# A change to a kernel

A Trainium2 kernel in Tile. Each change is traced through the code before it is run; then its result is given, and at the end why.

## The inputs

From the reference program:

~~~python
D_MODEL = 1024
BATCH = 1
SEQ = 256
DEPTH = 1
CHUNK = 64
D_POOL = D_MODEL // 2
POOL_WINDOWS = (2, 4, 8, 16)
POOL_GROUPS = len(POOL_WINDOWS)
POOL_GROUP_DIM = D_POOL // POOL_GROUPS
D_CONV = D_MODEL // 2
CONV_WIDTH = 3
D_IN = D_POOL + 3 * D_CONV + 2 * D_MODEL
N_KEYS = 128
N_EXPERTS = N_KEYS * N_KEYS
PEER_HEADS = 8
PEER_QUERY_DIM = 256
PEER_HALF = PEER_QUERY_DIM // 2
PEER_TOPK = 16
PEER_TOKEN_BLOCK = 128
RMS_EPS = 1e-6
DEPTH_2 = 2
N_A_LAYERS = DEPTH_2 // 2
N_B_LAYERS = DEPTH_2 - N_A_LAYERS
MEM_LEN = 256
MEM_HEADS = 4
MEM_HEAD_DIM = 64
MEM_W = MEM_HEADS * MEM_HEAD_DIM
MIX_W = D_MODEL
MAIN_W = MIX_W - MEM_W
GLA_HEADS = 4
GLA_DV = MAIN_W // GLA_HEADS
GLA_DK = GLA_DV // 2
GLA_RANK = 16
GLA_GATE_NORM = 16.0
GLA_CHUNK = 16
NSA_HEADS = 12
NSA_GROUPS = 4
NSA_HEAD_DIM = MAIN_W // NSA_HEADS
NSA_REP = NSA_HEADS // NSA_GROUPS
CMP_BLOCK = 32
CMP_STRIDE = 16
CMP_HIDDEN = 128
SEL_BLOCK = 64
SEL_TOPK = 16
WINDOW = 512
Q_BLOCK = 64
REL_BUCKETS = 32
def setup_inputs(seed=0):
    out = dict(first_inputs(seed))
    for name, value in second_inputs(seed + 1).items():
        if name != "x":
            out[name + "_2"] = value
    return out
def setup_inputs(seed=0):
    import zlib
    import numpy as np
    out = dict(_drawn_inputs(seed))
    spreads = {}
    factors = {'pool_scale': 3.101,
     'norm_mix_2': 5.157,
     'norm_mem_2': 8.0,
     'norm_ffn_2': 4.96,
     'conv_b_2': 8.0,
     'gla_b_gate_2': 8.0,
     'gla_out_norm_2': 8.0,
     'kv_norm_2': 8.0,
     'cmp_pos_2': 20.031,
     'cmp_b1_2': 200.0,
     'cmp_b2_2': 200.0,
     'final_norm_2': 22.917,
     'rel_bias_2': 3.903}
    for name, (base, spread) in spreads.items():
        noise = np.random.default_rng([zlib.crc32(name.encode()), seed]).standard_normal(out[name].shape)
        drawn = base * np.exp(spread * noise) if base else spread * noise
        out[name] = jnp.asarray(drawn.astype(out[name].dtype))
    for name, factor in factors.items():
        out[name] = (out[name] * factor).astype(out[name].dtype)
    return out
~~~

## The kernel

This version passes the check below. Parts that the changes do not touch are left out, as marked.

~~~python
import numpy as np
from contextlib import ExitStack
import concourse.bass as bass
import concourse.tile as tile
from concourse import mybir
from concourse.masks import make_identity
F32 = mybir.dt.float32
F32R = mybir.dt.float32r
U32 = mybir.dt.uint32
AF = mybir.ActivationFunctionType
OP = mybir.AluOpType
AX = mybir.AxisListType
# ... lines 13 to 23 left out
def bucket(d):
    d = np.maximum(d, 0)
    big = 16 + (np.log(np.maximum(d, 1).astype(np.float32) / np.float32(16))
                / np.float32(np.log(8.0)) * np.float32(16)).astype(np.int32)
    return np.where(d < 16, d, np.minimum(big, 31))
# ... lines 29 to 47 left out
def layout(I):
    I = {k: np.asarray(v) for k, v in I.items()}
# ... lines 50 to 96 left out
    P["nsa_q"] = cols(qp)
    P["nsa_g"] = cols(z[:, 768:804], 36)
    P["nsa_mq"] = cols(z[:, 804:])
    z = I["w_kv_shared_2"].reshape(1024, 6, 256)
    P["kv_f"] = cols(np.concatenate([z[:, 0], z[:, 1], z[:, 2], z[:, 4]], 1))
    P["kv_t"] = np.concatenate([z[:, 3], z[:, 5]], 1).reshape(4, 2, 128, 512).transpose(0, 2, 1, 3).reshape(4, 128, 1024)
# ... lines 103 to 130 left out
def operand(pool, n=2, tag=None, bufs=None):
    def make(nm):
        return [pool.tile([128, 4, T], F32R, name=nm, tag=tag or nm, bufs=bufs) for _ in range(n)]
    return Pair(make("xh"), make("xl"))
class Flow:
    def __init__(self, k, srcs):
        self.k, self.srcs = k, srcs
        self.raw, self.hl, self.c = [], [], 0
# ... lines 139 to 141 left out
            raw = self.k.wr.tile([128, 1024], F32, name="raw")
# ... lines 143 to 145 left out
    def high(self, n):
        while len(self.hl) < min(n, len(self.srcs)):
# ... lines 148 to 150 left out
            hi = self.k.wh.tile([128, 1024], F32R, name="whi", bufs=4)
# ... lines 152 to 173 left out
    def pe(self, d, *fs):
        self.mms.setdefault(self.t + d, []).extend(fs)
# ... lines 176 to 219 left out
    def chain(self, d, *fs):
        for i, f in enumerate(fs):
            self.at(d + i, f)
class K:
    def __init__(self, ctx, tc, A, srcs):
        self.ctx, self.tc, self.nc, self.A = ctx, tc, tc.nc, A
        nc = self.nc
        self.const = ctx.enter_context(tc.tile_pool(name="const", bufs=1, side="left"))
        self.wr = ctx.enter_context(tc.tile_pool(name="wr", bufs=3, side="left"))
        self.wh = ctx.enter_context(tc.tile_pool(name="wh", bufs=3, side="left"))
        self.xop = ctx.enter_context(tc.tile_pool(name="xop", bufs=2, side="left"))
        self.ps = ctx.enter_context(tc.tile_pool(name="ps", bufs=4, space=PSUM))
        self.pa = ctx.enter_context(tc.tile_pool(name="pa", bufs=1, space=PSUM))
# ... lines 233 to 244 left out
        self.flow = Flow(self, srcs)
# ... lines 246 to 249 left out
        return self.ps.tile(shape, F32, name="bank")
# ... lines 251 to 257 left out
    def unit(self, out, X, n=128, part=slice(0, 8), order=range(8)):
# ... lines 259 to 264 left out
    def linear(self, X, then, n=128, m=2, order=range(8)):
        ps = self.bank([128, 2, T])
        for i in range(m):
            self.flow.tick(self.unit(ps[0:n, i], X, n, order=order), *([lambda: then(ps)] if i == m - 1 else []))
    def halved(self, X, then, n=128, m=2):
        ps = self.bank([128, 2, T])
        for i in range(m):
            one, two = (self.unit(ps[0:n, i], X, n, slice(j, j + 4)) for j in (0, 4))
            self.flow.halves(one, two, *([lambda: then(ps)] if i == m - 1 else []))
# ... lines 274 to 297 left out
        ps = self.bank([128, 2, T])
# ... lines 299 to 304 left out
        ps = self.bank([128, 4, 128])
# ... lines 306 to 308 left out
    def take_x(self):
        self.xs = ExitStack()
        self.xp = self.xs.enter_context(self.tc.tile_pool(name="xres", bufs=1, side="left"))
# ... lines 312 to 330 left out
class Enter:
    def __init__(self, k, x, pool, X=None, gain=None):
        self.k, self.x, self.X, self.gain = k, x, X, gain
# ... lines 334 to 369 left out
    def project(self, Y, order=range(8)):
        for i in range(4):
            self.k.linear(Y, lambda ps, i=i: self.piece(i, ps), order=order)
# ... lines 373 to 377 left out
def block1(k, x):
    tc, nc, A, flow = k.tc, k.nc, k.A, k.flow
    with ExitStack() as st:
        p = st.enter_context(tc.tile_pool(name="b1", bufs=1, side="right"))
        w = st.enter_context(tc.tile_pool(name="b1w", bufs=2, side="right"))
        X = operand(k.xop)
# ... lines 384 to 415 left out
        rb = bc(r, 2)
        W0 = 16
        def zpool(i):
            return lambda ps: nc.vector.tensor_mul(zp[:, i:i + 2, W0:], ps, rb)
        for i in (0, 2):
            k.linear(X, zpool(i))
# ... lines 422 to 445 left out
        def conv_in(i):
            return lambda ps: nc.vector.tensor_mul(up[:, i:i + 2, 2:], ps, rb)
        for i in (0, 2):
            k.linear(X, conv_in(i))
# ... lines 450 to 456 left out
        def gate_in(i):
            def f(ps):
                t = w.tile([128, 2, T], F32, name="tv")
                nc.vector.tensor_mul(t, ps, rb)
# ... lines 461 to 465 left out
        for i in (0, 2):
            k.linear(X, gate_in(i))
        ch = operand(p, 1, "ch", 2)
        def conv_out(i):
            def f(ps):
                t = w.tile([128, 2, T], F32, name="tv")
                nc.vector.tensor_mul(t, ps, rb)
# ... lines 473 to 476 left out
        for i in (0, 2):
            k.linear(X, conv_out(i))
        ga = p.tile([128, 8, T], F32, name="ga")
        gb = p.tile([128, 8, T], F32, name="gb")
        def sig(g, i):
            def f(ps):
                s = slice(i, i + 2)
                nc.vector.tensor_mul(g[:, s], ps, rb)
                flow.at(0, lambda: nc.scalar.activation(g[:, s], g[:, s], AF.Sigmoid))
            return f
        for g in (ga, gb):
            for i in range(0, 8, 2):
                k.linear(X, sig(g, i))
# ... lines 490 to 526 left out
def peer(k, x, acc):
    tc, nc, A = k.tc, k.nc, k.A
    S = k.flow
    with ExitStack() as st:
        s12 = ExitStack()
        pA = st.enter_context(tc.tile_pool(name="pA", bufs=4, side="right"))
        p1 = s12.enter_context(tc.tile_pool(name="pe1", bufs=1, side="right"))
        p2 = s12.enter_context(tc.tile_pool(name="pe2", bufs=2, side="right"))
        qs = pA.tile([128, 8192], F32, name="A")
# ... lines 536 to 538 left out
        st_ = pA.tile([128, 8192], F32, name="A")
        sc = st_[:, 0:4096].rearrange("p (a b c) -> p a b c", a=2, b=16)
        tmp = st_[:, 4096:].rearrange("p (a b t) -> p a b t", a=2, b=8)
        X = operand(k.xop)
# ... lines 543 to 548 left out
        po = ohs.enter_context(tc.tile_pool(name="oh", bufs=8, side="left"))
# ... lines 550 to 601 left out
        def weigh():
# ... lines 603 to 608 left out
            def two():
# ... lines 610 to 613 left out
                def turn_():
                    for a in range(2):
                        for i, t in enumerate((sel[:, a, 0], sel[:, a, 1], g[:, 8 * a:8 * a + 8])):
# ... lines 617 to 629 left out
        def gate(t0):
            o2 = po.tile([128, GT, 128], F32, name="o2", bufs=2)
# ... lines 632 to 666 left out
                act.append(pA.tile([128, 32, T], F32, name="A"))
# ... lines 668 to 701 left out
        ps = None
# ... lines 703 to 764 left out
        mem = Mem(k, k.xp)
# ... lines 766 to 771 left out
        for i in range(127):
            if i % 4 == 1 and i + 3 < 128:
                S.at(0, lambda i=i: split(i + 3))
            if i == 36:
                mt = pA.tile([128, 8192], F32, name="A")
                part = lambda n: mt[:, n * 2048:(n + 1) * 2048].rearrange("p (a t) -> p a t", a=8)
                S.at(0, lambda: mem.load(part(0)))
            if 44 <= i < 48:
                S.at(0, lambda i=i: mem.square(part(1), i - 44))
            if i == 52:
                S.at(0, lambda: mem.stat(part(1)))
            if i == 68:
                M = mem.operand(pA, "A", 8192)
            if 70 <= i < 86 and i % 2 == 0:
                S.at(0, lambda i=i: mem.split(0, M, (i - 70) // 2))
# ... lines 787 to 791 left out
        mem.keys(0, M)
        mem.values(0, M)
        la.first()
        return xt, mem, la
def mem_sources(A, i):
    return [A[f"w_mk{i}"][b] for b in range(2)] + [A[f"w_mv{i}"][b] for b in range(2)]
class Mem:
    def __init__(self, k, pool):
        self.k = k
        self.r = pool.tile([128, T], F32, name="memr")
        self.rT = pool.tile([128, 2], F32, name="memrT")
        self.kT = [pool.tile([128, 2, T], F32, name=f"kT{i}") for i in range(2)]
        self.v = [pool.tile([128, 2, T], F32, name=f"mv{i}") for i in range(2)]
    def load(self, x):
        self.x = x
        self.k.nc.gpsimd.dma_start(x, self.k.A["memT"])
    def square(self, sq, i):
        self.k.nc.scalar.activation(sq[:, 2 * i:2 * i + 2], self.x[:, 2 * i:2 * i + 2], AF.Square)
    def stat(self, sq):
        self.k.fold(sq)
        self.k.statistics(sq[:, 0], self.r, rT=self.rT)
    def operand(self, pool, tag, n):
        t = pool.tile([128, n], F32R, name="M", tag=tag)
        h = [t[:, i * 1024:(i + 1) * 1024].rearrange("p (a t) -> p a t", a=4) for i in range(4)]
        return Pair(h[0:2], h[2:4])
    def split(self, i, M, j):
        self.k.split_scaled(M.hi(j), M.lo(j), self.x[:, j], self.k.v(f"norm_mem_2{i}", j))
    def keys(self, i, M):
        k = self.k
        k.linear(M, lambda ps: k.nc.vector.tensor_mul(self.kT[i], ps, bc(self.r, 2)))
    def values(self, i, M):
        k = self.k
        ps = k.bank([128, 2, T])
        for b in range(2):
            def f(hi, lo, b=b):
                for kt in range(4):
                    s = slice(kt * 256, (kt + 1) * 256)
                    for m in range(2):
                        c = slice(m * 128, (m + 1) * 128)
                        kk = 4 * b + kt
                        k.mm3(ps[:, m], M.hi(kk)[:, c], M.lo(kk)[:, c], hi[:, s], lo[:, s], kk == 0 and m == 0, kk == 7, skip=True)
            k.flow.tick(f)
        def out():
            for m in range(2):
                k.nc.scalar.activation(self.v[i][:, m], ps[:, m], AF.Copy, scale=self.rT[:, m:m + 1])
        k.flow.at(0, out)
class MemAttend:
    def __init__(self, k, p, mq, mem, i, Y, tag):
        nc = k.nc
        self.k, self.p, self.mq, self.Y = k, p, mq, Y
        self.kb = p.tile([128, 2, 2, T], F32, name="kb", tag=tag, bufs=2)
        self.vp = p.tile([128, 2, 4, 128], F32, name="vp", tag=tag, bufs=2)
        nc.gpsimd.memset(self.kb, 0.0)
        nc.gpsimd.memset(self.vp, 0.0)
        for j in range(2):
            c = slice(64 * j, 64 * j + 64)
            nc.gpsimd.tensor_copy(self.kb[c, :, j], mem.kT[i][c])
# ... lines 849 to 857 stand in the diff
        i = 2 * a + b
        ps = k.bank([128, 2, T])
        nc.tensor.matmul(ps, self.mq[:, b, ta], self.kb[:, b], start=True, stop=True)
        pr = self.p.tile([128, 2, T], F32, name="mp", bufs=2)
        pT = self.p.tile([128, 2, 2, 128], F32, name="mpT", bufs=2)
        mx, sm = self.mx[:, i], self.sm[:, i]
        def ex():
            nc.vector.tensor_reduce(mx, ps, axis=AX.X, op=OP.max, negate=True)
            nc.vector.tensor_scalar(mx, mx, 0.125, None, op0=OP.mult)
            for j in range(2):
                nc.scalar.activation(pr[:, j], ps[:, j], AF.Exp, bias=mx[:, j:j + 1], scale=0.125, accum_out=sm[:, j:j + 1])
            flow.at(0, scale)
        def scale():
            nc.vector.reciprocal(sm, sm)
            for j in range(2):
                nc.vector.tensor_scalar(pr[:, j], pr[:, j], sm[:, j:j + 1], None, op0=OP.mult)
            flow.now(turns)
        def turns():
            pt = k.bank([128, 2, 2, 128])
            for j in range(2):
                for m in range(2):
                    nc.tensor.transpose(pt[:, j, m], pr[:, j, m * 128:(m + 1) * 128], k.ident)
            def out():
                nc.scalar.activation(pT, pt, AF.Copy)
                flow.now(product)
            flow.at(0, out)
        def product():
            o = k.bank([128, 512])[:, 0:128]
            for j in range(2):
                for m in range(2):
                    nc.tensor.matmul(o, self.vp[:, m, 2 * b + j], pT[:, j, m], start=j + m == 0, stop=j + m == 2)
            flow.at(0, lambda: k.split(self.Y().hi(6 + b)[:, ta], self.Y().lo(6 + b)[:, ta], o))
        flow.at(0, ex)
def turn(k, X, main, i):
    nc = k.nc
    ps = k.bank([128, 2, T])
    for j in range(2):
        for a in range(2):
            nc.tensor.transpose(ps[:, j, a * 128:(a + 1) * 128], main[:, a, (i + j) * 128:(i + j + 1) * 128], k.ident)
    return lambda: k.split(X.hi2(i), X.lo2(i), ps)
def layer_a_sources(A):
    s = [A["gla_q0"][0]] + [A["gla_q"][i] for i in range(3)] + [A["gla_k"][i] for i in range(4)]
    s += [A["gla_v"][i] for i in range(8)] + [A["gla_mq"][i] for i in range(2)] + [A["gla_g"][i] for i in range(8)]
    return s + mem_sources(A, 1) + [A["w_o0"][i] for i in range(8)]
LV = (5, 6, 8, 10, 12, 14, 15, 16)
LQ = (6, 7, 9, 11, 13, 15, 16, 18)
LK = (6, 7, 9, 11, 13, 15, 17, 19)
LG = ((6, 7), (7, 8), (8, 9), (10, 11), (12, 13), (14, 15), (16, 17), (18, 18), (19,))
LO = 20
class PrepA:
    def __init__(self, k, acc, sq, tmp):
        nc, flow = k.nc, k.flow
# ... lines 910 to 915 left out
        self.X = operand(k.xop)
# ... lines 917 to 938 left out
    def means(self):
        k = self.k
        self.ps = k.bank([128, 2, T])
        for i, s in enumerate((self.sq[:, 0], self.s2[:, 0])):
# ... lines 943 to 950 left out
def layer_a(k, x, mem, prep):
    tc, nc, A, flow = k.tc, k.nc, k.A, k.flow
    X = prep.X
    with ExitStack() as st:
        p = st.enter_context(tc.tile_pool(name="la", bufs=1, side="right"))
# ... lines 956 to 959 left out
        E = [p.tile([128, 4, T], F32, name="E", bufs=8) for i in range(8)]
# ... lines 961 to 964 left out
        mq = p.tile([128, 2, T], F32, name="mq")
# ... lines 966 to 969 left out
        on = p.tile([128, 192], F32, name="on")
# ... lines 971 to 992 left out
        flow.at(4, lambda: mem.load(work))
# ... lines 994 to 1051 left out
        ssq = p.tile([128, 2, 4], F32, name="ssq")
        junk = p.tile([128, 192], F32, name="junk", bufs=2)
        def outputs(a):
            pss = [k.bank([128, 512]) for b in range(2)]
            o = [pss[h // 2][:, (h % 2) * 192:(h % 2 + 1) * 192] for h in range(4)]
            for h in range(4):
                c = slice(h * 192, (h + 1) * 192)
                if a == 1:
                    nc.tensor.matmul(o[h], S[2][:, h], v[:, 0, c], start=True, stop=False)
                nc.tensor.matmul(o[h], S[a][:, h], v[:, a, c], start=a == 0, stop=True)
            def sums():
                for h in range(4):
                    j = p.tile([128, 192], F32, name="junk", bufs=2)
                    nc.scalar.activation(j, o[h], AF.Square, accum_out=ssq[:, a, h:h + 1])
                k.rstd(ssq[:, a], ssq[:, a], 1.0 / 192)
            def scale():
                for h in range(4):
                    nc.vector.scalar_tensor_tensor(main[:, a, h * 192:(h + 1) * 192], o[h], ssq[:, a, h:h + 1], on, op0=OP.mult, op1=OP.mult)
                if a == 0:
                    flow.now(lambda: outputs(1))
            flow.at(0, sums)
            flow.at(1, scale)
        flow.pe(LO, lambda: outputs(0))
        for l, d in enumerate(LV):
            flow.at(d, lambda l=l: level(l))
        for l, d in enumerate(LQ):
            flow.at(d, lambda l=l: times_q(l))
        for l, d in enumerate(LK):
            flow.at(d, lambda l=l: times_k(l))
        for l, d in enumerate(LG):
            for a, t in enumerate(d):
                flow.pe(t, lambda l=l - 1, a=a + (l == 8): gram(l, a))
        flow.at(1, low_rank)
        flow.at(1, lambda: heads(q, rq, 0)(prep.q01))
        flow.tick(k.unit(prep.q23[0:96, 1], X, 96), lambda: heads(q, rq, 2)(prep.q23))
        k.linear(X, heads(kk, r, 0), 96)
        k.linear(X, heads(kk, r, 2), 96)
        def tokens(t, func, then=None):
            acc = k.accs([128, 512])
            acc = [[acc[2 * a + b][:, 0:384] for b in range(2)] for a in range(2)]
            def out():
                for a in range(2):
                    for b in range(2):
                        nc.scalar.activation(t[:, a, b * 384:(b + 1) * 384], acc[a][b], func, scale=rT[:, a:a + 1])
                if then:
                    then()
            k.token_major(acc, X, 768, 384, out)
        tokens(v, AF.Copy)
        box = {}
        def Y():
            if "Y" not in box:
                box["Y"] = operand(p, 2, "E", 8)
# ... lines 1104 to 1110 stand in the diff
        def finish():
            for a in range(2):
                nc.vector.tensor_mul(main[:, a], main[:, a], g[:, a])
            flow.now(lambda: turns((0, 2)))
            flow.pe(0, lambda: turns((4,)))
        def turns(js):
            for j in js:
                flow.at(0, turn(k, Y(), main, j))
        tokens(g, AF.Silu, lambda: flow.at(0, finish))
        mem.keys(1, M)
        mem.values(1, M)
        X = operand(k.xop)
        Enter(k, x, p, X, "norm_ffn_20").project(Y())
        flow.tick()
        return X
def ffn_sources(A, i):
    s = []
    for j in range(25):
        if j < 22:
            s += [A[f"w_up{i}"][j], A[f"w_up{i}"][22 + j]]
        if j >= 3:
            s.append(A[f"w_dn{i}"][j - 3])
    return s
def ffn(k, x, X, li, out=None, extra=None):
    tc, nc, A, flow = k.tc, k.nc, k.A, k.flow
    with ExitStack() as st:
        p = st.enter_context(tc.tile_pool(name="ff", bufs=1, side="right"))
        w = st.enter_context(tc.tile_pool(name="ffw", bufs=3, side="right"))
        rb = bc(k.r, 2)
        us = [p.tile([128, 2, 2 + T], F32, name=f"u{i}") for i in range(3)]
        for u in us:
            nc.gpsimd.memset(u[:, :, 0:2], 0.0)
        acc = k.accs([128, 2, T])
        k.statistics(k.sum[:, 0], k.r)
        if extra:
            extra(p)
        if out is not None:
            fn = p.tile([128, 1024], F32, name="fn")
            nc.gpsimd.dma_start(fn, A["fnorm"].to_broadcast([128, 1024]))
            accb = [[acc[2 * a + b].rearrange("p a t -> p (a t)") for b in range(2)] for a in range(2)]
            def residual(a):
                for j in range(8):
                    nc.tensor.matmul(accb[a][j // 4][:, (j % 4) * 128:(j % 4 + 1) * 128], x[:, j, a * 128:(a + 1) * 128], k.ident,
                                     start=j % 4 == 0, stop=False, skip_group_check=True)
            flow.at(0, lambda: residual(0))
            flow.at(1, lambda: residual(1))
        F = {}
        junk = p.tile([128, 1], F32, name="junk")
        def up(j):
            def product(ps):
                u = us[j % 3]
                if j == 21:
                    for b in range(2):
                        nc.vector.tensor_mul(u[:, b, 2:], ps[:, b], k.r)
                else:
                    nc.vector.tensor_mul(u[:, :, 2:], ps, rb)
                c = w.tile([128, 2, T], F32, name="c")
                def first():
                    for b in range(2):
                        i = 22 * b + j
                        nc.scalar.activation(c[:, b], u[:, b, 0:T], AF.Identity, bias=k.v(f"conv_b_2{li}", i), scale=k.v(f"conv_w_2{li}0", i))
                def taps():
                    for t in (1, 2):
                        for b in range(2):
                            nc.vector.scalar_tensor_tensor(c[:, b], u[:, b, t:T + t], k.v(f"conv_w_2{li}{t}", 22 * b + j), c[:, b], op0=OP.mult, op1=OP.add)
                def gate():
                    nc.scalar.activation(c[:, 0], c[:, 0], AF.Silu)
                    nc.vector.tensor_mul(c[:, 0], c[:, 0], c[:, 1])
                def cut():
                    F[j] = w.tile([128, T], F32R, name="fh", bufs=5), w.tile([128, T], F32R, name="fl", bufs=5)
                    k.split(*F[j], c[:, 0])
                if j < 21:
                    flow.chain(0, first, taps, gate, cut)
                else:
                    for s in (first, taps, gate, cut):
                        s()
                    nc.scalar.activation(junk, k.eps, AF.Sqrt)
            k.linear(X, product if j < 21 else lambda ps: flow.late(-1, lambda: product(ps)))
        def down(js, ws):
            if out is None:
                for n in range(8):
                    s = slice(n * 128, (n + 1) * 128)
                    for j, (hi, lo) in zip(js, ws):
                        k.mm3(acc[n // 2][:, n % 2], hi[:, s], lo[:, s], *F[j], j == 0 and n % 2 == 0, j == 21, skip=True)
                return
            for a in range(2):
                c = slice(a * 128, (a + 1) * 128)
                for j, (hi, lo) in zip(js, ws):
                    for b in range(2):
                        s = slice(b * 512, (b + 1) * 512)
                        k.mm3(accb[a][b], F[j][0][:, c], F[j][1][:, c], hi[:, s], lo[:, s], False, j == 21, skip=True)
        for j in range(23):
            if j < 22:
                up(j)
            if j >= 3:
                flow.tick(lambda hi, lo: down([j - 3], [(hi, lo)]))
        flow.both(lambda *ws: down([20, 21], ws))
        if out is None:
            return acc
        for a in range(2):
            s2 = p.tile([128, 4], F32, name="s2", bufs=2)
            y = p.tile([128, 2, 512], F32, name="y", bufs=2)
            for b in range(2):
                nc.scalar.activation(y[:, b], accb[a][b], AF.Square, accum_out=s2[:, b:b + 1])
            nc.vector.tensor_add(s2[:, 2:3], s2[:, 0:1], s2[:, 1:2])
            k.rstd(s2[:, 3:4], s2[:, 2:3], 1.0 / D)
# ... lines 1217 to 1229 stand in the diff
    def __init__(self, k, p, dr):
        self.k = k
        self.bias = p.tile([128, 12, 256], F32, name="bias")
        self.bcm = p.tile([128, 2, 3, 4, 32], F32, name="bcm")
        self.cm = p.tile([128, 2, 32], F32, name="cm")
        self.Fd = dr.tile([12, 384], F32, name="Fd")
        self.Gd = dr.tile([512, 12], F32, name="Gd")
    def start(self, p):
        k, nc, A = self.k, self.k.nc, self.k.A
        self.ce = p.tile([33, 896], F32, name="ce")
        self.tb = p.tile([33, 12], F32, name="tb")
        self.flip = p.tile([128, 128], F32, name="flip")
        self.F = p.tile([12, 384], F32, name="F")
        self.hk = p.tile([128, 12, 256], F32, name="hk")
        self.G = p.tile([128, 4, 12], F32, name="G")
        self.hc = p.tile([128, 2, 15, 12], F32, name="hc")
        nc.gpsimd.dma_start(self.ce, A["c_e"])
        nc.gpsimd.memset(self.tb, 1.0)
        nc.gpsimd.dma_start(self.tb[0:32], A["rel"])
        nc.gpsimd.dma_start(self.flip, A["c_flip"])
        nc.gpsimd.dma_start(self.cm.rearrange("p a n -> p (a n)"), A["c_cmask"])
        nc.gpsimd.memset(self.bcm, -1.0e30)
        k.flow.pe(6, self.table)
        k.flow.pe(8, self.coarse)
        for i in range(6):
            k.flow.pe(40 + 2 * i, lambda i=i: self.flips(i))
    def table(self):
        k, nc = self.k, self.k.nc
        ps = k.bank([128, 512])
        nc.tensor.matmul(ps[0:12, 0:384], self.tb, self.ce[:, 0:384], start=True, stop=True)
        def out():
            nc.scalar.activation(self.F, ps[0:12, 0:384], AF.Copy)
            nc.gpsimd.dma_start(self.Fd, self.F)
            fa = self.Fd[:]
            nc.gpsimd.dma_start(self.hk, bass.AP(tensor=fa.tensor, offset=fa.offset, ap=[[1, 128], [384, 12], [1, 256]]))
        k.flow.at(0, out)
    def flips(self, i):
        k, nc = self.k, self.k.nc
        ps = k.bank([128, 2, T])
        for j in range(2):
            nc.tensor.matmul(ps[:, j], self.flip, self.hk[:, 2 * i + j], start=True, stop=True)
        k.flow.at(0, lambda: nc.scalar.activation(self.bias[:, 2 * i:2 * i + 2], ps, AF.Copy))
    def coarse(self):
        k, nc = self.k, self.k.nc
        ps = k.bank([128, 512])
        for m in range(4):
            s = slice(384 + m * 128, 384 + (m + 1) * 128)
            nc.tensor.matmul(ps[:, m * 12:(m + 1) * 12], self.ce[:, s], self.tb, start=True, stop=True)
        def out():
            nc.scalar.activation(self.G, ps[:, 0:48].rearrange("p (m h) -> p m h", m=4), AF.Copy)
            nc.gpsimd.dma_start(self.Gd.rearrange("(m p) h -> p m h", p=128), self.G)
            ga = self.Gd[:]
            for a in range(2):
                nc.gpsimd.dma_start(self.hc[:, a], bass.AP(tensor=ga.tensor, offset=ga.offset + (1 + 128 * a) * 12, ap=[[12, 128], [192, 15], [1, 12]]))
                v = self.hc[:, a].rearrange("p n (u v r) -> p r u v n", u=2, v=2)
                for rr in range(3):
                    nc.gpsimd.tensor_copy(self.bcm[:, a, rr].rearrange("p (v u) n -> p u v n", v=2)[:, :, :, 0:15], v[:, rr])
        k.flow.at(0, out)
def layer_b(k, x, acc, mem, sta):
    tc, nc, A, flow = k.tc, k.nc, k.A, k.flow
    with ExitStack() as st:
        p = st.enter_context(tc.tile_pool(name="lb", bufs=1, side="right"))
        X = operand(k.xop)
        Z = operand(p, 2, "Z", 4)
        en = Enter(k, x, p, X, "kv_norm_2")
        r, rq = k.r, p.tile([128, T], F32, name="rq")
        rT = p.tile([128, 2], F32, name="rT")
        rb = bc(r, 2)
        for i in range(4):
            en.absorb(i, acc[i])
            en.gains(i)
            if i:
                en.lows(i - 1)
        en.lows(3)
        flow.finish()
        for i in range(4):
            en.square(i)
            en.add(i)
# ... lines 1308 to 1314 stand in the diff
        w2v = p.tile([128, 64], F32, name="w2v")
        b2v = p.tile([128, 64], F32, name="b2v")
        for i in range(2):
            nc.gpsimd.dma_start(w1[i].rearrange("p a b -> p (a b)"), A[f"cmp_w1{i}"])
            nc.gpsimd.dma_start(cp[i], A[f"cmp_pos{i}"])
        nc.gpsimd.dma_start(w2k, A["cmp_w2k"])
        nc.gpsimd.dma_start(b2k, A["cmp_b2k"])
        nc.gpsimd.dma_start(w2v, A["cmp_w2v"])
        nc.gpsimd.dma_start(b2v, A["cmp_b2v"].to_broadcast([128, 64]))
        kcb = p.tile([128, 2, 2, 32], F32, name="kcb")
        nc.gpsimd.memset(kcb, 0.0)
        vbd = p.tile([128, 4, 64], F32, name="vbd")
        nc.gpsimd.memset(vbd, 0.0)
        fl = p.tile([128, 16, 4, 16], F32, name="fl")
        hd = p.tile([128, 2, 4, 32], F32, name="hd")
        he = p.tile([128, 4, 16], F32, name="he")
        nc.gpsimd.memset(fl, 0.0)
        nc.gpsimd.memset(hd, 0.0)
        kc2 = [p.tile([128, 2, T], F32, name=f"kc{i}") for i in range(2)]
        pr = p.tile([128, 4, T], F32, name="pr")
        def compress(i):
            for h in range(2):
                s = kc2[i][64 * h:64 * h + 64]
                nc.gpsimd.dma_start(pr[0:64, h::2], s)
                nc.gpsimd.dma_start(pr[64:128, h::2, 0:T - 1], s[:, :, 1:])
            def position():
                src = pr.rearrange("p g (n c s) -> p c g n s", c=8, s=2)
                for j in range(2):
                    c = slice(8 * j, 8 * j + 8)
                    blk = src[:, :, :, 14 + j::-1, 0] if j == 0 else src[:, :, :, 15:0:-1, 0]
                    nc.vector.tensor_tensor(fl[:, c, :, 0:15], blk, cp[i][:, c, None, None].to_broadcast([128, 8, 4, 15]), op=OP.add)
                flow.pe(0, first)
            def first():
                ps = k.bank([128, 512])
                for c in range(16):
                    nc.tensor.matmul(ps[:, 0:64], w1[i][:, c], fl[:, c].rearrange("p g n -> p (g n)"), start=c == 0, stop=c == 15)
                def hidden():
                    nc.scalar.activation(hd[:, i, :, 0:16], ps[:, 0:64].rearrange("p (g n) -> p g n", g=4), AF.Silu,
                                         bias=k.v(f"cmp_b1_2{i}", 0), scale=1.0)
                    flow.now(second)
                flow.at(0, hidden)
            def second():
                ps = k.bank([128, 512])
                hf = hd[:, i].rearrange("p g n -> p (g n)")
                if i == 0:
                    nc.tensor.matmul(ps[:, 0:128], w2k, hf, start=True, stop=True)
                    def out():
                        for u in range(2):
                            c = slice(64 * u, 64 * u + 64)
                            v = ps[c, 0:128].rearrange("p (v u n) -> p u v n", v=2, u=2)[:, u]
                            nc.vector.tensor_scalar(kcb[c, :, u], v, b2k[c], None, op0=OP.add)
                    flow.at(0, out)
                else:
                    nc.tensor.matmul(ps[:, 0:64], hf, w2v, start=True, stop=True)
                    def out():
                        for g in range(4):
                            s = slice(32 * g, 32 * g + 32)
                            nc.vector.tensor_add(vbd[s, g], ps[s, 0:64], b2v[s])
                    flow.at(0, out)
            flow.at(1, position)
# ... lines 1375 to 1385 left out
        mq = p.tile([128, 2, T], F32, name="mq")
# ... lines 1387 to 1412 left out
        def arrived(i, n=1):
            left[i] = left.get(i, 0) + n
            if left[i] == 6:
                flow.at(0, lambda: k.split(Y().hi(i), Y().lo(i), st2[i // 2][0][:, i % 2]))
        def group(a, br, i):
            n = 128 * (a + 1)
            ta = slice(a * 128, (a + 1) * 128)
            vi, rr = i // 3, i % 3
            ps = k.bank([128, 2, n])
            nc.tensor.matmul(ps, q[:, i, ta], kb[br - 1][:, vi, :, 0:n], start=True, stop=True)
            sc = p.tile([128, 512], F32, name="sc", bufs=4)
            scv = sc[:, 0:2 * n].rearrange("p (h n) -> p h n", h=2)
            mx = p.tile([128, 2], F32, name="mx", bufs=3)
            sm = sums[:, br - 1, a, i]
            def add():
                nc.vector.tensor_tensor(scv, ps, sta.bias.rearrange("p (u i) t -> p u i t", u=2)[:, :, i, 256 - n:], op=OP.add)
                nc.vector.tensor_reduce(mx, scv, axis=AX.X, op=OP.max, negate=True)
            def ex():
                for u in range(2):
                    nc.scalar.activation(scv[:, u], scv[:, u], AF.Exp, bias=mx[:, u:u + 1], scale=1.0, accum_out=sm[:, u:u + 1])
            def scale():
                nc.vector.reciprocal(sm, sm)
                nc.vector.tensor_tensor(sm, sm, gv[:, a, br, vi, rr], op=OP.mult)
                for u in range(2):
                    nc.vector.tensor_scalar(scv[:, u], scv[:, u], sm[:, u:u + 1], None, op0=OP.mult)
                flow.now(turns)
            def turns():
                pt = k.bank([128, 2, n])
                for u in range(2):
                    for m in range(a + 1):
                        cc = slice(m * 128, (m + 1) * 128)
                        nc.tensor.transpose(pt[:, u, cc], scv[:, u, cc], k.ident)
                def out():
                    pT = p.tile([128, 512], F32, name="pT", bufs=2)
                    pv = pT[:, 0:2 * n].rearrange("p (h n) -> p h n", h=2)
                    nc.scalar.activation(pv, pt, AF.Copy)
                    flow.now(lambda: product(pv))
                flow.at(0, out)
            def product(pv):
                for u in range(2):
                    for m in range(a + 1):
                        accumulate(i, a, vp[br - 1][:, m, 2 * vi + u], pv[:, u, m * 128:(m + 1) * 128])
                arrived(i)
            flow.chain(0, add, ex, scale)
        def compressed(a):
            ta = slice(a * 128, (a + 1) * 128)
            ps = k.bank([128, 6, 2, 32])
            for i in range(6):
                nc.tensor.matmul(ps[:, i], q[:, i, ta], kcb[:, i // 3], start=True, stop=True)
            pc = p.tile([128, 3, 4, 32], F32, name="pc", bufs=2)
            mx = p.tile([128, 3, 4], F32, name="cmx", bufs=2)
            sm = p.tile([128, 3, 4], F32, name="csm", bufs=2)
            pT = p.tile([128, 3, 128], F32, name="pcT", bufs=2)
            def add():
                for vi in range(2):
                    s = slice(2 * vi, 2 * vi + 2)
                    nc.vector.tensor_add(pc[:, :, s], ps[:, 3 * vi:3 * vi + 3], sta.bcm[:, a, :, s])
                nc.vector.reduce_max(mx, pc, axis=AX.X)
                nc.vector.tensor_tensor(pc, pc, mx[:, :, :, None].to_broadcast([128, 3, 4, 32]), op=OP.subtract)
            def ex():
                nc.scalar.activation(pc, pc, AF.Exp)
            def mask():
                nc.vector.tensor_mul(pc.rearrange("p r g n -> p (r g) n"), pc.rearrange("p r g n -> p (r g) n"), bc(sta.cm[:, a], 12))
                nc.vector.reduce_sum(sm, pc, axis=AX.X)
                nc.vector.tensor_scalar(sm, sm, 1e-30, None, op0=OP.max)
                nc.vector.reciprocal(sm, sm)
                for vi in range(2):
                    s = sm[:, :, 2 * vi:2 * vi + 2]
                    nc.vector.tensor_tensor(s, s, gv[:, a, 0, vi], op=OP.mult)
                nc.vector.tensor_tensor(pc, pc, sm[:, :, :, None].to_broadcast([128, 3, 4, 32]), op=OP.mult)
                flow.now(turns)
            def turns():
                pt = k.bank([128, 4, 128])
                for rr in range(3):
                    nc.tensor.transpose(pt[:, rr], pc[:, rr].rearrange("p g n -> p (g n)"), k.ident)
                def out():
                    nc.scalar.activation(pT, pt[:, 0:3], AF.Copy)
                    flow.now(product)
                flow.at(0, out)
            def product():
                for i in range(6):
                    accumulate(i, a, vbd[:, 2 * (i // 3):2 * (i // 3) + 2].rearrange("p g d -> p (g d)"), pT[:, i % 3])
                    arrived(i)
            flow.chain(0, add, ex, mask)
        gs = p.tile([36, T], F32, name="gs")
        def gates(ps):
            nc.vector.tensor_mul(gs, ps[0:36, 0], r[0:36])
            nc.scalar.activation(gs, gs, AF.Exp, scale=-1.0)
            nc.vector.tensor_scalar(gs, gs, 1.0, None, op0=OP.add)
            nc.vector.reciprocal(gs, gs)
            flow.now(gates_turn)
        def gates_turn():
            ps = k.bank([128, 2, T])
            for a in range(2):
                nc.tensor.transpose(ps[:, a, 0:36], gs[:, a * 128:(a + 1) * 128], k.ident[0:36, 0:36])
            flow.at(0, lambda: nc.vector.tensor_copy(gt, ps[:, :, 0:36]))
# ... lines 1509 to 1516 stand in the diff
            for i, d in enumerate(ds):
                flow.pe(d, lambda br=br, a=a, i=i: group(a, br, i))
        for a in range(2):
            flow.pe(COMP + a, lambda a=a: compressed(a))
# ... lines 1521 to 1535 stand in the diff
        flow.tick()
        return X
def whole(tc, A, out):
    with ExitStack() as ctx:
        srcs = block1_sources(A) + peer_sources(A) + mem_sources(A, 0) + layer_a_sources(A)
        srcs += ffn_sources(A, 0) + layer_b_sources(A) + ffn_sources(A, 1)
        with tc.manual_schedule():
            k = K(ctx, tc, A, srcs)
            x = k.take_x()
            acc = block1(k, x)
            x, mem, prep = peer(k, x, acc)
            X = layer_a(k, x, mem, prep)
            with tc.tile_pool(name="sta", bufs=1, side="right") as ps, tc.tile_pool(name="std", bufs=1, space=bass.MemoryType.DRAM) as pd:
                sta = Static(k, ps, pd)
                acc = ffn(k, x, X, 0, None, sta.start)
                X = layer_b(k, x, acc, mem, sta)
            ffn(k, x, X, 1, out)
            assert k.flow.done()
            k.xs.close()
def kernel(**inputs):
    import concourse.bacc as bacc
    from concourse.bass_utils import run_bass_kernel_spmd
    nc = bacc.Bacc("TRN2", target_bir_lowering=False, num_devices=1)
    arrays, A = {}, {}
    for name, a in layout(inputs).items():
        arrays[f"in_{name}_dram"] = a
        A[name] = nc.dram_tensor(f"in_{name}_dram", a.shape, mybir.dt.from_np(a.dtype), kind="ExternalInput").ap()
    out = nc.dram_tensor("out_0_dram", (T, D), F32, kind="ExternalOutput").ap()
    with tile.TileContext(nc) as tc:
        whole(tc, A, out)
    r = run_bass_kernel_spmd(nc, [arrays], core_ids=[0])
    return r.results[0]["out_0_dram"].reshape(1, T, D)
~~~

## The check

Each version is built for the chip and then run in the instruction-level simulator with its race detector on. The run must end, and the outputs must be finite and agree with the reference within bounds. A version can fail by a data race, a semaphore race, a deadlock, NaN or inf, wrong values, a read of memory that it has not written, or a refusal by the build. The simulator fills memory that was never written with NaN and refuses most reads of bytes that still belong to an earlier tile. Tile gives a tile its slot at its first write; tiles of one tag take their slots in the order in which the code first writes them, while other ready work may be reordered; a deadlock over slots is found when the kernel is built.

## Change 1, to the kernel above

~~~diff
--- before.py
+++ after.py
@@ -849,9 +849,9 @@
             nc.gpsimd.tensor_copy(self.vp[:, :, j::2, c], mem.v[i].rearrange("p m (h d) -> p m h d", h=4)[:, :, j::2])
         self.sm = p.tile([128, 4, 2], F32, name="msum")
         self.mx = p.tile([128, 4, 2], F32, name="mmx")
-    def start(self, d, gap=1):
-        for i in range(4):
-            self.k.flow.pe(d + gap * i, lambda i=i: self.group(i // 2, i % 2))
+    def start(self, ds):
+        for i, d in enumerate(ds):
+            self.k.flow.pe(d, lambda i=i: self.group(i // 2, i % 2))
     def group(self, a, b):
         k, nc, flow = self.k, self.k.nc, self.k.flow
         ta = slice(a * 128, (a + 1) * 128)
@@ -1104,7 +1104,7 @@
             return box["Y"]
         ma = MemAttend(k, p, mq, mem, 0, Y, "kv")
         k.linear(X, lambda ps: nc.vector.tensor_mul(mq, ps, bc(r, 2)))
-        ma.start(1, 2)
+        ma.start(range(1, 9, 2))
         M = operand(p, 2, "E", 8)
         for j in range(8):
             flow.at(j, lambda j=j: mem.split(1, M, j))
@@ -1217,13 +1217,13 @@
             for b in range(2):
                 nc.vector.scalar_tensor_tensor(y[:, b], accb[a][b], s2[:, 3:4], fn[:, b * 512:(b + 1) * 512], op0=OP.mult, op1=OP.mult)
                 nc.sync.dma_start(out[a * 128:(a + 1) * 128, b * 512:(b + 1) * 512], y[:, b])
-PAIRS = {(1, 0): range(0, 12, 2), (1, 1): range(1, 12, 2), (2, 1): range(14, 26, 2), (2, 0): range(15, 26, 2)}
-COMP = 12
-MEMB = (17, 2)
-LASTB = 31
+PAIRS = {(1, 0): range(0, 12, 2), (1, 1): range(1, 12, 2), (2, 1): range(12, 24, 2), (2, 0): range(13, 24, 2)}
+COMP = 25
+MEMB = (24, 27, 28, 29)
+LASTB = 34
 def layer_b_sources(A):
-    s = [A["kv_f"][i] for i in (4, 5)] + [A["kv_t"][i] for i in range(4)] + [A["kv_f"][i] for i in range(4)]
-    s += [A["nsa_g"][0]] + [A["nsa_q"][i] for i in range(6)] + [A["kv_f"][i] for i in (6, 7)]
+    s = [A["kv_f"][i] for i in (4, 5)] + [A["kv_t"][i] for i in range(4)] + [A["nsa_g"][0]]
+    s += [A["nsa_q"][i] for i in range(6)] + [A["kv_f"][i] for i in (6, 7, 0, 1, 2, 3)]
     s += [A["nsa_mq"][i] for i in range(2)]
     return s + [A["w_o1"][i] for i in range(8)]
 class Static:
@@ -1308,7 +1308,7 @@
         k.statistics(k.sum[:, 0], r, more=[lambda: nc.vector.tensor_scalar(rq, r, 0.125, None, op0=OP.mult)], rT=rT)
         for j in range(8):
             flow.late(1 + j // 2, lambda j=j: k.split_scaled(Z.hi(j), Z.lo(j), x[:, j], k.v("norm_mix_21", j)))
-        w1 = [p.tile([128, 16, 128], F32, name="w1", tag="big", bufs=2) for i in range(2)]
+        w1 = [p.tile([128, 16, 128], F32, name="w1", bufs=2) for i in range(2)]
         cp = [p.tile([128, 16], F32, name=f"cp{i}") for i in range(2)]
         w2k = p.tile([128, 128], F32, name="w2k")
         b2k = p.tile([128, 1], F32, name="b2k")
@@ -1509,8 +1509,6 @@
         k.linear(X, keys(kb[0]))
         av = [k.pa.tile([128, 512], F32, name=f"acc{2 + i}") for i in range(2)]
         k.token_major([[av[0]], [av[1]]], X, 512, 512, values)
-        for i in range(2):
-            k.linear(X, lambda ps, i=i: (nc.vector.tensor_mul(kc2[i], ps, rb), compress(i)))
         k.linear(Z, gates, 36, 1)
         k.linear(Z, lambda ps: nc.vector.tensor_mul(q[:, 0:2], ps, bc(rq, 2)))
         for (br, a), ds in PAIRS.items():
@@ -1521,15 +1519,17 @@
         for i in (2, 4):
             k.halved(Z, lambda ps, i=i: nc.vector.tensor_mul(q[:, i:i + 2], ps, bc(rq, 2)))
         k.halved(X, keys(kb[1]))
+        for i in range(2):
+            k.halved(X, lambda ps, i=i: (nc.vector.tensor_mul(kc2[i], ps, rb), compress(i)))
         box = {}
         def Y():
             if "Y" not in box:
                 box["Y"] = operand(p, 2, "Z", 4)
             return box["Y"]
-        ma = MemAttend(k, p, mq, mem, 1, Y, "big")
-        ma.start(MEMB[0] - 12, MEMB[1])
+        ma = MemAttend(k, p, mq, mem, 1, Y, "mkv")
+        ma.start([d - 20 for d in MEMB])
         k.halved(Z, lambda ps: nc.vector.tensor_mul(mq, ps, rb))
-        for i in range(LASTB - 16):
+        for i in range(LASTB - 24):
             flow.tick()
         X = operand(k.xop)
         Enter(k, x, p, X, "norm_ffn_21").project(Y(), (6, 7, 0, 1, 2, 3, 4, 5))
~~~

### Trace

1. Hunks in order.
 - `MemAttend.start(self, ds)`: explicit distances replace `d + gap * i`; touches only when `group` runs.
 - `layer_a`: `ma.start(range(1, 9, 2))`.
 - Constants: `PAIRS` for branch 2 becomes 12..23, `COMP` 25, `MEMB` four numbers, `LASTB` 34; `layer_b_sources` moves `kv_f` 0..3 behind `kv_f` 6, 7.
 - `w1` loses `tag="big"` and gets a tag of its own with 2 slots.
 - The two `kc2` projections leave their place after `token_major`.
 - They return as `k.halved` after `keys(kb[1])`; `MemAttend` uses tag `"mkv"`, distances `d - 20`, and idle ticks `LASTB - 24`.

2. `start` in layer A. Before: 1, 3, 5, 7. Now `range(1, 9, 2)` gives 1, 3, 5, 7. Indices `i // 2, i % 2` are unchanged. Identical.

3. Does the weight stream match its consumers? New list: `kv_f` 4, 5; four `kv_t`; `nsa_g`; six `nsa_q`; `kv_f` 6, 7, 0, 1, 2, 3; two `nsa_mq`; eight `w_o1`. Consumers: `keys(kb[0])` takes two; `token_major` takes four; `gates` (m=1) one; `q[:, 0:2]` two; `halved` for i = 2, 4 takes four; `keys(kb[1])` two (6, 7); two `kc2` calls take 0, 1 and 2, 3; `mq` two; `project` eight. Every item meets its consumer.

4. Tick arithmetic. In the earlier code `MEMB[0] - 12` followed three `halved` calls and `LASTB - 16` followed four, so one call is 4 ticks (two sources, two halves each). With t = 0 at the `PAIRS` loop: q[2:4] takes 0..3, q[4:6] 4..7, `kb[1]` 8..11, kc0 12..15, kc1 16..19, mq 20..23. At `ma.start` t = 20, so `d - 20` gives 4, 7, 8, 9; after mq t = 24 and 34 - 24 = 10 idle ticks follow. The constants agree.

5. Is `kb[1]` written before branch 2 starts at tick 12 instead of 14? Its last half is at tick 11. The analogous tight pair already in use is q[2:4], finished at tick 3 and read by `group(0, 1, 2)` at tick 4. The same one-tick distance holds, provided `keys` writes in its callback; that body is among lines left out. `mq` finishes at 23 and its first reader is at 24, the same distance with a visible direct `tensor_mul`. For `kb[1]` a small doubt remains.

6. Is `kcb` and `vbd` ready for `compressed` at 25? kc0 ends at 15: DMAs into `pr` at 16, `position` at 18, `first` at 19, `hidden` and `second` at 20, then the write of `kcb` at 21. kc1 ends at 19, so `vbd` is written at 25, ahead of `compressed` in that tick. `kcb` is read at 25; `vbd` is read only in `product`, after `add`, `ex`, `mask` and the turns, about 29. Both writes are emitted earlier, and Tile adds the semaphores.

7. Sharing of `pr` and `fl` between the two compressions. The second DMA into `pr` is emitted at tick 20, after `position` for i = 0 at 18. `fl` is rewritten at 22, after `first` for i = 0. The earlier code spaced these by two linear ticks, now four; the gap widened and closes.

8. X lifetime. The old `X` is read to tick 19; the new `operand(k.xop)` is created after tick 33, so its slots come free from reads already emitted. `Z` is last read at tick 23.

9. Y takes the four `Z` slots. First call of `Y()`: the memory group at 24 reaches its `k.split` only after `ex`, `scale`, `turns`, `out` and `product`, and `arrived` reaches 6 only with `compressed(1)` at 26 or later. Both follow tick 23, so no write into a `Z` slot is emitted before the last Z read. No cycle appears.

10. `arrived` counts: for each i, four groups plus two compressed give 6. The last arrival moves from the groups to `compressed(1)`: add 27, ex 28, mask 29, product 30, split 31. Memory group at 29: four further hops to its split, at most 33. `project` starts at 34, reading chunks 6, 7 first. All of Y is emitted by then. The first accumulator into each `(i, a)` is still branch 1, so a first-use start flag is unaffected; the `accumulate` body is left out.

11. Rotation of `mp` and `mpT`, 2 slots each, with groups now at 27, 28, 29. Group 29 writes `mp` at about 29 in `ex`; the tile of group 27 was read by its transposes after `scale` at about 28. `mpT` of 27 is read by `product` at about 29, ahead of the write for 29 at about 31. Groups' `sc` (4), `pT` (2) and `mx` (3) keep their one-per-tick spacing.

12. Banks: `ps` has 4 slots. Apart from the hand-over from kc1 to mq at tick 20, ticks 17 to 23 carry one `halved` bank, one group score bank, one `pt`, and now at moments the `first` or `second` bank of `compress`. That makes four; a fifth would need two of these unevacuated at once. `hidden` is emitted before `second` takes its bank, and the score bank is released by `add` in `flow.at(0)`. The `Flow` body that fixes the order is left out, so four is tight but no cycle is shown. From tick 24 no halved bank exists, while memory groups and compressed overlap the group tails.

13. Why separate tags? Under `"big"` the `MemAttend` tiles at tick 20 would share slots with `w1`, read by `first` for kc1 after tick 20. With `"mkv"` the memsets wait for no later matmul, so that slot cycle is avoided. `w1` has two tiles and two slots; `kb` and `vp` likewise.

14. Space: `w1` keeps 2 × 8 KiB; `mkv` adds 2 × 4 KiB, since [2, 2, 256] and [2, 4, 128] fp32 are 4096 bytes each. So `lb` grows by 8192 bytes. The Trainium skill's SBUF page gives about 208 KiB usable. A rough sum: wr, wh, xop and the residual near 73 KiB, `const` a few, `sta` 15.25, `lb` near 108; about 200, before the `Enter` scratch that is left out. The total cannot be formed; it is the main remaining risk.

15. Engine legality: no new kind of operand. `halved` callbacks read PSUM on VectorE and write fp32 to SBUF, with `rb` the same operand; DMAs touch SBUF only.

16. Weighing. Sources, ticks, Y lifetime and compression order all agree. The riskiest new access is the read of `kb[1]` at tick 12, covered by the same one-tick distance as q[2:4]; next come the 8 KiB of space and the four banks. Nothing printed shows a failure, so the forecast is a pass, with a build refusal for space or a slot deadlock as the alternatives.

Verdict before the run: it passes the check (chance of passing: 66 in 100).

### Result

The version passed the check.

## Why change 1 passed

A near version deadlocked:

~~~text
DeadlockException: Deadlock detected!
Tile vp_17294 (needed by I-17296, InstMemset from kernel.py::845) is waiting for a slot of tag 'big' of pool 'lb' (bufs=2); all of that tag's slots are held by kb_17293, w1_16275.
Tile raw_17751 (needed by I-17752, InstDMACopy from kernel.py::144) is waiting for a slot of tag 'raw' (without tag= or offset=, a tile's tag is its name) of pool 'wr' (bufs=3); all of that tag's slots are held by raw_17304, raw_17386, raw_17721.
[cut]
~~~

From that version to this one:

~~~diff
--- before.py
+++ after.py
@@ -1309,5 +1309,5 @@
         for j in range(8):
             flow.late(1 + j // 2, lambda j=j: k.split_scaled(Z.hi(j), Z.lo(j), x[:, j], k.v("norm_mix_21", j)))
-        w1 = [p.tile([128, 16, 128], F32, name="w1", tag="big", bufs=2) for i in range(2)]
+        w1 = [p.tile([128, 16, 128], F32, name="w1", bufs=2) for i in range(2)]
         cp = [p.tile([128, 16], F32, name=f"cp{i}") for i in range(2)]
         w2k = p.tile([128, 128], F32, name="w2k")
@@ -1527,5 +1527,5 @@
                 box["Y"] = operand(p, 2, "Z", 4)
             return box["Y"]
-        ma = MemAttend(k, p, mq, mem, 1, Y, "big")
+        ma = MemAttend(k, p, mq, mem, 1, Y, "mkv")
         ma.start([d - 20 for d in MEMB])
         k.halved(Z, lambda ps: nc.vector.tensor_mul(mq, ps, rb))
~~~

The easiest place to break was the pair of memsets in `MemAttend`, now built right after the late `kc2` projections. `w1 = [... name="w1", bufs=2)` and `MemAttend(k, p, mq, mem, 1, Y, "mkv")` keep it right: `kb` and `vp` take slots that no `w1` holds.

The near version gave all four tiles tag `big` with two slots. Its message shows `vp_17294` waiting while `kb_17293` and `w1_16275` hold both. Likely `kb` took the slot of `w1[0]`, done after the first `compress`, and `w1_16275` is `w1[1]`. Its last reader is `first` for `i=1`, which `flow.at(1, position)` and `flow.pe(0, first)` defer; the second `kc2` projection ends just before the constructor, so `compress(1)` comes after it in the code, its `nc.gpsimd` DMAs into `pr` stand behind the memset in GpSimd's fixed order, and those matmuls need `pr` through `fl`. The `raw_17751` wait on the weight stream is likely part of the same stall, since the message is cut.

The rule, from the message, is that a first write waits until a slot of its tag is released. The kernel before the change also shared `big`, but there `compress` ran before the `PAIRS` loop, twelve ticks ahead of the constructor, so the `w1` reads were issued first.

The trace in hindsight. The forecast was right. Step 13 decided it: it named the `w1` slot cycle under `big` that the near run shows, and closed it by the new tag. 

Recounted: 24 ticks up to the idle loop, 10 idle ticks, six arrivals for each `i`, 8192 bytes of growth, 15.25 KiB for `sta`.

Steps 5, 10, 11 and 12 rested partly on the left-out bodies of `Flow`, `keys` and `accumulate`, and step 14 on a total that could not be formed. The pass settles space, slot order and the one-tick `kb[1]` distance for this build and simulator; the bank count of step 12 is settled only in that no deadlock arose. Behaviour on a chip: not run.

To carry over. When work is moved later in a manually scheduled Tile kernel, check every tag its tiles share with tiles first written nearby: the last read of the old tile must not depend on work written behind the first write that needs its slot on that write's engine, or the tag needs more slots or the tags must be separate.
